# Rescheduling the layer-1 output projection and its tail, with operand splitting, query/key evacuation and layer-boundary ordering

A Trainium2 kernel in Tile, reviewed for correctness before it was run.

## The reference

~~~python
import math
import jax, jax.numpy as jnp
from jax import lax
import numpy as np
D_MODEL = 1024
BATCH = 1
SEQ = 1024
DEPTH = 2
HEAD_DIM = 64
N_A_LAYERS = DEPTH // 2
N_B_LAYERS = DEPTH - N_A_LAYERS
MAIN_W = (3 * D_MODEL) // 4
DIFF_HEADS = MAIN_W // (2 * HEAD_DIM)
DIFF_W = DIFF_HEADS * 2 * HEAD_DIM
SB_HEADS = MAIN_W // HEAD_DIM
SB_W = SB_HEADS * HEAD_DIM
MEM_HEADS = 4
MEM_LEN = 256
MEM_W = D_MODEL - MAIN_W
MEM_HEAD_DIM = MEM_W // MEM_HEADS
MIX_W = DIFF_W + MEM_W
A_IN = 3 * DIFF_W + MEM_W + MIX_W
B_IN = SB_W + MEM_W + MIX_W
ROPE_DIM = HEAD_DIM // 4
ROPE_THETA = 500000.0
BLOCK = 128
EPS = 1e-6
kernel_name = "yoco_diffattn_stickbreak_memory_hybrid"
def rms_norm(x, g):
    xf = x.astype(jnp.float32)
    y = xf * lax.rsqrt(jnp.mean(xf * xf, axis=-1, keepdims=True) + EPS)
    return (y * g.astype(jnp.float32)).astype(x.dtype)
def rope_cos_sin(positions):
    inv = ROPE_THETA ** (-jnp.arange(0, ROPE_DIM, 2, dtype=jnp.float32) / ROPE_DIM)
    ang = positions.astype(jnp.float32)[..., None] * inv
    return jnp.cos(ang), jnp.sin(ang)
def apply_partial_rope(x, cos, sin):
    half = ROPE_DIM // 2
    c = cos[:, :, None, None, :].astype(x.dtype)
    s = sin[:, :, None, None, :].astype(x.dtype)
    x1 = x[..., :half]
    x2 = x[..., half:ROPE_DIM]
    return jnp.concatenate([x1 * c - x2 * s, x2 * c + x1 * s, x[..., ROPE_DIM:]], axis=-1)
def diff_attention(q, k, v, lam):
    S = q.shape[3]
    scale = HEAD_DIM ** -0.5
    outs = []
    for i in range(S // BLOCK):
        s0, s1 = i * BLOCK, (i + 1) * BLOCK
        sc = jnp.einsum('bchqd,bchkd->bchqk', q[:, :, :, s0:s1], k[:, :, :, :s1]).astype(jnp.float32) * scale
        mask = (s0 + jnp.arange(BLOCK))[:, None] >= jnp.arange(s1)[None, :]
        p = jax.nn.softmax(jnp.where(mask, sc, -jnp.inf), axis=-1)
        w = p[:, 0] - lam * p[:, 1]
        outs.append(jnp.einsum('bhqk,bhkd->bhqd', w.astype(v.dtype), v[:, :, :s1]))
    return jnp.concatenate(outs, axis=2)
def stick_breaking_attention(q, k, v):
    S = q.shape[2]
    scale = HEAD_DIM ** -0.5
    outs = []
    for i in range(S // BLOCK):
        s0, s1 = i * BLOCK, (i + 1) * BLOCK
        z = jnp.einsum('bhqd,bhkd->bhqk', q[:, :, s0:s1], k[:, :, :s1]).astype(jnp.float32) * scale
        mask = (s0 + jnp.arange(BLOCK))[:, None] > jnp.arange(s1)[None, :]
        log_beta = jax.nn.log_sigmoid(z)
        log_1m = jnp.where(mask, jax.nn.log_sigmoid(-z), 0.0)
        suffix = lax.cumsum(log_1m, axis=3, reverse=True) - log_1m
        a = jnp.exp(jnp.where(mask, log_beta + suffix, -jnp.inf))
        outs.append(jnp.einsum('bhqk,bhkd->bhqd', a.astype(v.dtype), v[:, :, :s1]))
    return jnp.concatenate(outs, axis=2)
def memory_attention(qm, mem, l, mem_norm, mem_w_kv, mem_q_norm, mem_k_norm):
    B, S, _ = qm.shape
    M = mem.shape[1]
    kvm = rms_norm(mem, mem_norm[l]) @ mem_w_kv[l]
    km, vm = jnp.split(kvm, 2, axis=-1)
    km = rms_norm(km.reshape(B, M, MEM_HEADS, MEM_HEAD_DIM), mem_k_norm[l])
    vm = vm.reshape(B, M, MEM_HEADS, MEM_HEAD_DIM)
    qh = rms_norm(qm.reshape(B, S, MEM_HEADS, MEM_HEAD_DIM), mem_q_norm[l])
    sc = jnp.einsum('bshd,bmhd->bhsm', qh, km).astype(jnp.float32) * (MEM_HEAD_DIM ** -0.5)
    p = jax.nn.softmax(sc, axis=-1)
    o = jnp.einsum('bhsm,bmhd->bshd', p.astype(vm.dtype), vm)
    return o.reshape(B, S, MEM_W)
def setup_inputs(seed: int = 0) -> dict:
    key = jax.random.key(seed)
    ks = jax.random.split(key, 24)
    nrm = lambda k, shape: jax.random.normal(k, shape, jnp.float32)
    gain = lambda k, shape: 1.0 + 0.02 * nrm(k, shape)
    s_in = D_MODEL ** -0.5
    return {
        "x": nrm(ks[0], (BATCH, SEQ, D_MODEL)),
        "mem": nrm(ks[1], (BATCH, MEM_LEN, D_MODEL)),
        "positions": jnp.broadcast_to(jnp.arange(SEQ, dtype=jnp.int32), (BATCH, SEQ)),
        "a_norm": gain(ks[2], (N_A_LAYERS, D_MODEL)),
        "a_w_in": nrm(ks[3], (N_A_LAYERS, D_MODEL, A_IN)) * s_in,
        "a_q_norm": gain(ks[4], (N_A_LAYERS, HEAD_DIM)),
        "a_k_norm": gain(ks[5], (N_A_LAYERS, HEAD_DIM)),
        "a_lambda_q1": 0.1 * nrm(ks[6], (N_A_LAYERS, HEAD_DIM)),
        "a_lambda_k1": 0.1 * nrm(ks[7], (N_A_LAYERS, HEAD_DIM)),
        "a_lambda_q2": 0.1 * nrm(ks[8], (N_A_LAYERS, HEAD_DIM)),
        "a_lambda_k2": 0.1 * nrm(ks[9], (N_A_LAYERS, HEAD_DIM)),
        "a_subln": gain(ks[10], (N_A_LAYERS, 2 * HEAD_DIM)),
        "a_w_out": nrm(ks[11], (N_A_LAYERS, MIX_W, D_MODEL)) * (MIX_W ** -0.5),
        "kv_norm": gain(ks[12], (D_MODEL,)),
        "w_kv_shared": nrm(ks[13], (D_MODEL, 2 * SB_W)) * s_in,
        "b_norm": gain(ks[14], (N_B_LAYERS, D_MODEL)),
        "b_w_in": nrm(ks[15], (N_B_LAYERS, D_MODEL, B_IN)) * s_in,
        "b_w_out": nrm(ks[16], (N_B_LAYERS, MIX_W, D_MODEL)) * (MIX_W ** -0.5),
        "mem_norm": gain(ks[17], (DEPTH, D_MODEL)),
        "mem_w_kv": nrm(ks[18], (DEPTH, D_MODEL, 2 * MEM_W)) * s_in,
        "mem_q_norm": gain(ks[19], (DEPTH, MEM_HEAD_DIM)),
        "mem_k_norm": gain(ks[20], (DEPTH, MEM_HEAD_DIM)),
    }
def reference(x, mem, positions, a_norm, a_w_in, a_q_norm, a_k_norm, a_lambda_q1, a_lambda_k1,
              a_lambda_q2, a_lambda_k2, a_subln, a_w_out, kv_norm, w_kv_shared, b_norm, b_w_in,
              b_w_out, mem_norm, mem_w_kv, mem_q_norm, mem_k_norm):
    B, S, D = x.shape
    cos, sin = rope_cos_sin(positions)
    k_sb = v_sb = None
    for i in range(DEPTH):
        if i < N_A_LAYERS:
            l = i
            h = rms_norm(x, a_norm[l])
            proj = h @ a_w_in[l]
            q, k, v, qm, gate = jnp.split(
                proj, [DIFF_W, 2 * DIFF_W, 3 * DIFF_W, 3 * DIFF_W + MEM_W], axis=-1)
            q = apply_partial_rope(rms_norm(q.reshape(B, S, 2, DIFF_HEADS, HEAD_DIM), a_q_norm[l]), cos, sin)
            k = apply_partial_rope(rms_norm(k.reshape(B, S, 2, DIFF_HEADS, HEAD_DIM), a_k_norm[l]), cos, sin)
            q = q.transpose(0, 2, 3, 1, 4)
            k = k.transpose(0, 2, 3, 1, 4)
            v = v.reshape(B, S, DIFF_HEADS, 2 * HEAD_DIM).transpose(0, 2, 1, 3)
            lambda_init = 0.8 - 0.6 * math.exp(-0.3 * i)
            lam = (jnp.exp(jnp.sum(a_lambda_q1[l] * a_lambda_k1[l]).astype(jnp.float32))
                   - jnp.exp(jnp.sum(a_lambda_q2[l] * a_lambda_k2[l]).astype(jnp.float32))
                   + lambda_init)
            o = diff_attention(q, k, v, lam).transpose(0, 2, 1, 3)
            o = (rms_norm(o, a_subln[l]) * (1.0 - lambda_init)).reshape(B, S, DIFF_W)
            om = memory_attention(qm, mem, i, mem_norm, mem_w_kv, mem_q_norm, mem_k_norm)
            y = jnp.concatenate([o, om], axis=-1) * jax.nn.silu(gate)
            x = x + y @ a_w_out[l]
        else:
            j = i - N_A_LAYERS
            if i == N_A_LAYERS:
                kv = rms_norm(x, kv_norm) @ w_kv_shared
                k_s, v_s = jnp.split(kv, 2, axis=-1)
                k_sb = k_s.reshape(B, S, SB_HEADS, HEAD_DIM).transpose(0, 2, 1, 3)
                v_sb = v_s.reshape(B, S, SB_HEADS, HEAD_DIM).transpose(0, 2, 1, 3)
            h = rms_norm(x, b_norm[j])
            proj = h @ b_w_in[j]
            q, qm, gate = jnp.split(proj, [SB_W, SB_W + MEM_W], axis=-1)
            q = q.reshape(B, S, SB_HEADS, HEAD_DIM).transpose(0, 2, 1, 3)
            o = stick_breaking_attention(q, k_sb, v_sb).transpose(0, 2, 1, 3).reshape(B, S, SB_W)
            om = memory_attention(qm, mem, i, mem_norm, mem_w_kv, mem_q_norm, mem_k_norm)
            y = jnp.concatenate([o, om], axis=-1) * jax.nn.silu(gate)
            x = x + y @ b_w_out[j]
    return x
_drawn_inputs = setup_inputs
def setup_inputs(seed=0):
    import zlib
    import numpy as np
    out = dict(_drawn_inputs(seed))
    spreads = {}
    factors = {'a_norm': 3.328,
     'a_q_norm': 7.348,
     'a_k_norm': 6.316,
     'a_lambda_q1': 5.236,
     'a_lambda_k2': 8.0,
     'a_subln': 6.139,
     'kv_norm': 8.0,
     'b_norm': 8.0,
     'mem_norm': 8.0,
     'mem_q_norm': 8.0,
     'mem_k_norm': 8.0}
    for name, (base, spread) in spreads.items():
        noise = np.random.default_rng([zlib.crc32(name.encode()), seed]).standard_normal(out[name].shape)
        drawn = base * np.exp(spread * noise) if base else spread * noise
        out[name] = __import__('jax').numpy.asarray(drawn.astype(out[name].dtype))
    for name, factor in factors.items():
        out[name] = (out[name] * factor).astype(out[name].dtype)
    return out
~~~

## The kernel before

This version passed the check below.

Parts that the change does not touch are left out, as marked.

~~~python
from contextlib import ExitStack
import concourse.bass as bass
import concourse.tile as tile
from concourse import mybir
from concourse._compat import with_exitstack
from concourse.masks import make_identity
F32 = mybir.dt.float32
F32R = mybir.dt.float32r
BF16 = mybir.dt.bfloat16
AF = mybir.ActivationFunctionType
ALU = mybir.AluOpType
AX = mybir.AxisListType
PSUM = bass.MemoryType.PSUM
EPS = 1e-6
LAMBDA_INIT = 0.2
NEG = -1e30
HP = 150
NH = 6
TWO_PI = 6.283185307179586476925286766559
GA, GKV, GB, GM, GS = 0, 8, 16, 24, 40
def _parts(value, bits, n):
    import math
# ... lines 23 to 32 left out
def trunk(ctx: ExitStack, tc: tile.TileContext, xT, memT, pos, gains, vecs, wA, wAm, wAg, wAo,
          wB, wBm, wBg, wBo, wM, invf, out):
    nc = tc.nc
    P = 128
    V, S, G, T = nc.vector, nc.scalar, nc.gpsimd, nc.tensor
    cst = ctx.enter_context(tc.tile_pool(name="cst", bufs=1))
    hp = ctx.enter_context(tc.tile_pool(name="hp", bufs=2))
    wp = ctx.enter_context(tc.tile_pool(name="wp", bufs=11))
    rawp = ctx.enter_context(tc.tile_pool(name="rawp", bufs=4))
    kp = ctx.enter_context(tc.tile_pool(name="kp", bufs=3))
    vp = ctx.enter_context(tc.tile_pool(name="vp", bufs=3))
    qp = ctx.enter_context(tc.tile_pool(name="qp", bufs=4))
    ep = ctx.enter_context(tc.tile_pool(name="ep", bufs=4))
    wtp = ctx.enter_context(tc.tile_pool(name="wtp", bufs=2))
    wk = ctx.enter_context(tc.tile_pool(name="wk", bufs=2))
    sm = ctx.enter_context(tc.tile_pool(name="sm", bufs=4))
    slp = ctx.enter_context(tc.tile_pool(name="slp", bufs=5))
    drp = ctx.enter_context(tc.tile_pool(name="drp", bufs=1, space=bass.MemoryType.DRAM))
    psc = ctx.enter_context(tc.tile_pool(name="psc", bufs=3, space=PSUM))
    ppj = ctx.enter_context(tc.tile_pool(name="ppj", bufs=2, space=PSUM))
    ptr = ctx.enter_context(tc.tile_pool(name="ptr", bufs=3, space=PSUM))
    y_dr = [drp.tile([2, 8, P, 512], F32, name=f"y_dr{l}") for l in range(2)]
    v_dr = [[drp.tile([P, 4, 256], F32, name=f"v_dr{h}{c}") for c in range(2)] for h in range(NH)]
    x1_dr = drp.tile([2, P, 8, 512], F32, name="x1_dr")
    ident0 = ep.tile([P, P], F32, name="ident0", tag="e")
    make_identity(nc, ident0)
    identR = cst.tile([P, P], F32R, name="identR")
    V.tensor_copy(identR, ident0)
    identF = identR.bitcast(F32)
    maskA = cst.tile([P, 512], BF16, name="maskA")
# ... lines 63 to 65 left out
    onesD = cst.tile([P, 1], F32, name="onesD")
    V.memset(onesD, 1.0 / 1024.0)
    onesV = cst.tile([P, 1], F32, name="onesV")
    V.memset(onesV, 1.0 / 128.0)
    mhalf = cst.tile([P, 8], F32, name="mhalf")
    V.memset(mhalf, -0.5)
    warm = cst.tile([P, 1], F32, name="warm")
    S.activation(warm, mhalf[:, :1], AF.Sin)
    gn = cst.tile([P, 41], F32, name="gn")
    nc.scalar.dma_start(gn, gains)
    vb = cst.tile([P, 6, 64], F32, name="vb")
    pos_i = cst.tile([P, 8], mybir.dt.int32, name="pos_i")
    def tt(eng, out_, a, b, op):
        eng.tensor_tensor(out_, a, b, op)
    def urgent(off=HP):
        return tc.high_priority(offset=off)
    def rsqrt_pool(t, n):
        with urgent():
            G.tensor_tensor(t, t, mhalf[:, :n], ALU.pow)
    def load_w(src, n, gcols=(), way="pool", raw=None):
        if raw is None:
            raw = rawp.tile([P, 384], F32, name="raw", tag="raw")
            if len(src.shape) == 3:
                nc.sync.dma_start(raw[:, :n].rearrange("p (k m) -> p k m", m=P), src)
            else:
                nc.sync.dma_start(raw[:, :n], src)
        w = wp.tile([P, 2, 384], F32R, name="w", tag="w")
        if way == "vector" and gcols:
            for a, b, g in gcols:
                S.activation(w[:, 0, a:b], raw[:, a:b], AF.Copy, scale=g)
                V.scalar_tensor_tensor(w[:, 1, a:b], raw[:, a:b], g, w[:, 0, a:b].bitcast(F32),
                                       ALU.mult, ALU.subtract)
            return w
        for a, b, g in gcols:
            G.tensor_scalar(raw[:, a:b], raw[:, a:b], g, 0.0, ALU.mult, ALU.add)
        if way == "pool":
            G.tensor_scalar(w[:, 0, :n], raw[:, :n], 1.0, 0.0, ALU.mult, ALU.add)
        else:
            S.copy(w[:, 0, :n], raw[:, :n])
        tt(V if way == "vector" else G, w[:, 1, :n], raw[:, :n], w[:, 0, :n].bitcast(F32), ALU.subtract)
        return w
    def load_packed(src, gbase=None, way="pool"):
        ws = []
        flat = src.rearrange("p k m -> p (k m)")
        for i, k0 in enumerate((0, 3, 6)):
            n = min(3, 8 - k0)
            gc = ()
            if gbase is not None:
                gc = [(j * P, (j + 1) * P, gn[:, gbase + k0 + j:gbase + k0 + j + 1]) for j in range(n)]
            ws.append(load_w(flat[:, k0 * P:(k0 + n) * P], n * P, gc, way))
        return lambda part, kt: ws[kt // 3][:, part, (kt % 3) * P:(kt % 3 + 1) * P]
    def load_turned(ws, i, src, gbase, way="act"):
        k0, n = 3 * i, min(3, 8 - 3 * i)
        if way == "vector":
            gc = [(j * P, (j + 1) * P, gn[:, gbase + k0 + j:gbase + k0 + j + 1]) for j in range(n)]
            ws[i] = load_w(src[:, k0:k0 + n, :], n * P, gc, way)
            return
        raw = rawp.tile([P, 384], F32, name="raw", tag="raw")[:, :n * P]
        r3 = raw.rearrange("p (k m) -> p k m", k=n)
        nc.sync.dma_start(r3, src[:, k0:k0 + n, :])
        tt(G, r3, r3, gn[:, gbase + k0:gbase + k0 + n].unsqueeze(2).broadcast_to([P, n, P]), ALU.mult)
        w = ws[i] = wp.tile([P, 2, 384], F32R, name="w", tag="w")
        S.copy(w[:, 0, :n * P], raw)
        tt(G, w[:, 1, :n * P], raw, w[:, 0, :n * P].bitcast(F32), ALU.subtract)
    def of_turned(ws):
        return lambda part, kt: ws[kt // 3][:, part, (kt % 3) * P:(kt % 3 + 1) * P]
    def load_flat(ws, kt, src, gbase, st, way="act", last=None):
        raw = rawp.tile([P, 384], F32, name="raw", tag="raw")[:, :256]
        if len(src.shape) == 3:
            nc.sync.dma_start(raw.rearrange("p (j m) -> p j m", j=2), src.rearrange("j p m -> p j m"))
        else:
            nc.sync.dma_start(raw, src)
        def new():
            return wp.tile([P, 768], F32R, name="wf", tag="w")
        j = kt % 3
        if kt < 6:
            if j < 2:
                st[j] = new()
            hi, lo = (st[j][:, 0:256], st[j][:, 256:512]) if j < 2 else (st[0][:, 512:768], st[1][:, 512:768])
        elif last is None:
            f = new()
            hi, lo = f[:, 0:256], f[:, 256:512]
        else:
            if kt == 6:
                st["x"] = last.tile([P, 2, 2, 256], F32R, name="wx", tag="v")
            hi, lo = st["x"][:, kt - 6, 0, :], st["x"][:, kt - 6, 1, :]
        g = gn[:, gbase + kt:gbase + kt + 1]
        if way == "vector":
            S.activation(hi, raw, AF.Copy, scale=g)
            V.scalar_tensor_tensor(lo, raw, g, hi.bitcast(F32), ALU.mult, ALU.subtract)
        else:
            G.tensor_scalar(raw, raw, g, 0.0, ALU.mult, ALU.add)
            S.copy(hi, raw)
            tt(G, lo, raw, hi.bitcast(F32), ALU.subtract)
        ws[kt] = (hi, lo)
    r_t = [cst.tile([P, 8], F32, name=f"r_t{l}") for l in range(2)]
    er_t = [cst.tile([P, 8], F32, name=f"er_t{l}") for l in range(2)]
    rb = cst.tile([P, 1024], F32, name="rb")
# ... lines 164 to 168 left out
    def load_x(src, c, gbase, l, hs, parts, st=None):
        st = {} if st is None else st
        def piece(k0, m, pool):
            if k0 == 0:
                hs[c] = hp.tile([P, 2, 8, 512], F32R, name="h", tag="h")
                if l == 0:
                    st["a"] = kp.tile([P, 2, 512], F32, name="accs", tag="k")
            h = hs[c]
            xs = pool.tile([P, m, 512], F32, name="xs", tag="wT" if pool is wtp else "e")
            nc.sync.dma_start(xs, src[:, k0:k0 + m, :])
            for j in range(m):
                kt = k0 + j
                if l == 0:
                    squares(st["a"], xs[:, j, :], kt, G if c and kt < 6 else V)
                if gbase is None:
                    S.copy(h[:, 0, kt, :], xs[:, j, :])
                    tt(V, h[:, 1, kt, :], xs[:, j, :], h[:, 0, kt, :].bitcast(F32), ALU.subtract)
                else:
                    g = gn[:, gbase + kt:gbase + kt + 1]
                    S.activation(h[:, 0, kt, :], xs[:, j, :], AF.Copy, scale=g)
                    V.scalar_tensor_tensor(h[:, 1, kt, :], xs[:, j, :], g, h[:, 0, kt, :].bitcast(F32),
                                           ALU.mult, ALU.subtract)
        r = r_t[l][:, 4 * c:4 * c + 4]
        def norms():
            ms = ptr.tile([P, 512], F32, name="ms", tag="tr")
            for b in range(4):
                T.matmul(ms[:, b:b + 1], st["a"][:, 0, b * P:(b + 1) * P], onesD, start=True, stop=True)
            V.tensor_scalar(r, ms[:, :4], EPS, None, ALU.add)
            V.tensor_scalar(er_t[l][:, 4 * c:4 * c + 4], r, EPS, None, ALU.mult)
            rsqrt_pool(r, 4)
        def rows():
            t = ptr.tile([P, 512], F32, name="rows", tag="tr")
            for b in range(4):
                T.matmul(t[:, b * P:(b + 1) * P], r[:, b:b + 1].broadcast_to([P, P]), identF,
                         start=True, stop=True)
            with urgent():
                S.copy(rb[:, c * 512:(c + 1) * 512], t)
        k0s = [sum(m for m, _ in parts[:i]) for i in range(len(parts))]
        return ([(0, lambda a=(k0, m, pool): piece(*a)) for k0, (m, pool) in zip(k0s, parts)],
                [(40, norms), (880, rows)])
    def load_h(src, c, hs, st):
        _, ((_, norms), (_, rows)) = load_x(src, c, None, 1, hs, ((2, ep),) * 4, st)
        xs = [None] * 4
        def load(i):
            xs[i] = ep.tile([P, 2, 512], F32, name="xs", tag="e")
            nc.sync.dma_start(xs[i], src[:, 2 * i:2 * i + 2, :])
        def piece(kt):
            if kt == 0:
                hs[c] = hp.tile([P, 2, 8, 512], F32R, name="h", tag="h")
# ... lines 218 to 224 left out
    rope = cst.tile([P, 2, 8, 2, 16], F32, name="rope", tag="tab")
    cg, sg = rope[:, 0], rope[:, 1]
    keep = {}
    def stick_mask():
        m = keep["m"] = cst.tile([P, 1024], BF16, name="stick", tag="tab")
# ... lines 230 to 232 left out
    def rope_tables():
        tab = vp.tile([P, 12, 64], F32, name="tab", tag="v")
# ... lines 235 to 243 left out
        MAGIC = 12582912.0
# ... lines 245 to 273 left out
    nlam = cst.tile([P, 1], F32, name="nlam")
    def lambdas():
        lv = ep.tile([P, 6, 64], F32, name="lv", tag="e")
        nc.scalar.dma_start(lv[:, 0:4, :], vecs[6:10].partition_broadcast(P))
        t = lv[:, 4:6, :]
        d = sm.tile([P, 2], F32, name="ld", tag="ld", bufs=1)
# ... lines 280 to 285 left out
    def new_nat():
        return wk.tile([P, 4, 4, 64], F32R, name="nat", tag="nat", bufs=3)
    for t_ in [new_nat() for _ in range(3)]:
        G.memset(t_.bitcast(F32), 0.0)
    def head_sums(ps):
        sq = wk.tile([P, 256], F32, name="sq", tag="sq")
        S.activation(sq, ps[:, :256], AF.Square, scale=0.125)
        ss = sm.tile([P, 4], F32, name="ss", tag="ss")
        V.tensor_reduce(ss, sq.rearrange("p (g d) -> p g d", d=64), AX.X, ALU.add)
        return ss
    def head_rs(ps, er, ss=None):
# ... lines 297 to 299 left out
        return ss
    def split4(A3, scale=None, eng=None):
        nat = new_nat()
        hi, lo = nat[:, :, 0:2, :], nat[:, :, 2, :]
# ... lines 304 to 312 left out
    def turn_q(nat, g):
        bank = ptr.tile([P, 512], F32, name="tb", tag="tr")
# ... lines 315 to 317 left out
        q = qp.tile([P, 4, P], F32R, name="q", tag="q")
# ... lines 319 to 321 left out
    def turn_k(nat, g):
        bank = ptr.tile([P, 512], F32, name="ta", tag="tr")
# ... lines 324 to 327 left out
    def mixed(main, fill):
# ... lines 329 to 339 left out
        return r
    def merge(main, fill):
        for _, f in mixed(main, fill):
            f()
    def mm3(o, a, b, first, last):
        T.matmul(o, a[0], b[0], start=first, stop=False)
        T.matmul(o, a[0], b[1], start=False, stop=False)
        T.matmul(o, a[1], b[0], start=False, stop=last)
    def P_chunks(u, b, hs):
        st = {}
        def go(kt):
            if kt == 0:
                st["ps"] = ppj.tile([P, 512], F32, name="pq", tag="pj")
# ... lines 353 to 359 left out
    def first_P(u, hs):
        st = []
        def go(kt):
            if kt == 0:
                st.extend(psc.tile([P, 512], F32, name="pq0", tag="sc") for _ in range(3))
                st.append(ptr.tile([P, 512], F32, name="pq0", tag="tr"))
# ... lines 366 to 377 left out
    def gate_chunks(l, t, wf, hs, c, split=False):
        st = {}
        def go(kt):
            if kt == 0:
                st["ps"] = ppj.tile([P, 512], F32, name="pg", tag="pj")
# ... lines 383 to 386 left out
        def evac():
            ps = st["ps"]
            tok = slice(c * 512, c * 512 + 512)
            sl = silu[(l, t, c)] = slp.tile([P, 512], F32, name="sl", tag="sl")
# ... lines 391 to 398 left out
            for o in (0, 256):
                g = sl[:, o:o + 256]
                a = wk.tile([P, 256], F32, name="ga", tag="tmp")
                e = wk.tile([P, 256], F32, name="ge", tag="tmp")
# ... lines 403 to 420 left out
    def pieces_of(b):
        L = (b + 1) * P
        return [(o, min(512, L - o)) for o in range(0, L, 512)]
    def scores(u, c, b, i):
        o, n = pieces_of(b)[i]
        (qh, ql), k = u.stacks(b, c), u.k[i]
        sc = psc.tile([P, 512], F32, name="sc", tag="sc")
# ... lines 428 to 433 left out
    def to_wT(w, nk, wT, qo, k0=0):
        t = ptr.tile([P, 512], F32, name="tw", tag="tr")
# ... lines 436 to 442 left out
    def new_wT(n):
        return [wtp.tile([P, 2, 4, 256], F32R, name="wT", tag="wT") for _ in range(n)]
# ... lines 445 to 460 left out
    def y_split(l, c):
        if (l, c) not in splits:
            splits[(l, c)] = hp.tile([P, 2, 8, 512], F32R, name="yh", tag="h")
        return splits[(l, c)]
    def halves(l, t, c, P0, P1):
        tmp = wk.tile([P, 256], F32, name="tmp", tag="tmp")
        y = wk.tile([P, 256], F32, name="y", tag="y")
# ... lines 468 to 481 left out
    rmem = cst.tile([P, 2], F32, name="rmem")
    ermem = cst.tile([P, 2], F32, name="ermem")
    class MemUnit:
# ... lines 485 to 488 left out
        def kv_products(self, banks):
            l = self.l
            st = {}
            def go(kt):
                if kt == 0:
                    pool, tag = banks
                    st["ps"] = [pool.tile([P, 512], F32, name="pm", tag=tag) for _ in range(2)]
                    if l == 0:
                        st["acc"] = wk.tile([P, 256], F32, name="accm", tag="y")
                x = rawp.tile([P, 384], F32, name="raw", tag="raw")[:, :256]
                nc.sync.dma_start(x, memT[:, kt, :])
                g = gn[:, GM + 8 * l + kt:GM + 8 * l + kt + 1]
                hm = wp.tile([P, 2, 384], F32R, name="hm", tag="w")
# ... lines 502 to 509 left out
                both = slp.tile([P, 512], F32, name="wkv", tag="sl")
# ... lines 511 to 518 left out
            def take():
                if l == 0:
                    ms = ptr.tile([P, 512], F32, name="ms", tag="tr")
# ... lines 522 to 527 left out
                for mb in range(2):
                    raw = slp.tile([P, 512], F32, name="kvp", tag="sl")
# ... lines 530 to 532 left out
        def kv_chunks(self):
            l = self.l
            st = {}
            def stats():
                self.km = kp.tile([P, 4, 256], F32R, name="km", tag="k")
                self.vm = vp.tile([P, 2, 4, 2, 64], F32R, name="vm", tag="v")
# ... lines 539 to 559 left out
        def evac(self, b, ps):
            l = self.l
            rs = head_rs(ps, er_t[0][:, b:b + 1] if l == 0 else EPS)
            A = wk.tile([P, 256], F32, name="A", tag="A")
# ... lines 564 to 576 left out
        def S(self, b):
            st = {}
            def go(i):
                if i == 0:
                    st["e"] = ep.tile([P, 1032], F32, name="e", tag="e")
                    st["l"] = sm.tile([P, 4], F32, name="ls", tag="ls")
                sc = psc.tile([P, 512], F32, name="sc", tag="sc")
# ... lines 584 to 588 left out
                nm = sm.tile([P, 2], F32, name="nm", tag="nm")
# ... lines 590 to 603 left out
        def W(self, b):
# ... lines 605 to 610 left out
            def av(i):
                t = ptr.tile([P, 512], F32, name="av", tag="tr")
# ... lines 613 to 622 left out
    class DiffUnit:
# ... lines 624 to 629 left out
        def evac(self, b, ps, ss=None):
            if b % 4 == 0:
                self.k.append(kp.tile([P, 2, 512], F32R, name="k", tag="k"))
                self.v.append(vp.tile([P, 4, 2, P], F32R, name="v", tag="v"))
            r = r_t[0][:, b:b + 1]
            rs = head_rs(ps, er_t[0][:, b:b + 1], ss)
            A = wk.tile([P, 256], F32, name="A", tag="A")
            B = wk.tile([P, 64], F32, name="B", tag="B", bufs=1)
# ... lines 638 to 658 left out
        def S(self, b):
            L = (b + 1) * P
# ... lines 661 to 663 left out
            def go(c, i):
                if c == 0 and i == 0:
                    if b % 2 == 0:
                        self.l2[b // 2] = sm.tile([P, 2], F32, name="l2", tag="l2")
                    st["l"] = sm.tile([P, 2, 2], F32, name="lsd", tag="ls")
                if i == 0:
                    st["m"] = sm.tile([P, 2], F32, name="nmd", tag="nm")
# ... lines 671 to 680 left out
                e = ep.tile([P, 1032], F32, name="e", tag="e")
# ... lines 682 to 691 left out
                rat = sm.tile([P, 1], F32, name="rat", tag="rat")
# ... lines 693 to 699 left out
        def W(self, b):
# ... lines 701 to 705 left out
            def av(k0, k1):
                if k0 == 0:
                    st["av"] = ptr.tile([P, 512], F32, name="av", tag="tr")
# ... lines 709 to 717 left out
                sq = wk.tile([P, 256], F32, name="sqo", tag="sq")
                S.activation(sq, o, AF.Square)
                og = wk.tile([P, 256], F32, name="og", tag="y")
                V.scalar_tensor_tensor(og, o, gn[:, GS:GS + 1], silu_cols(0, self.h, c), ALU.mult, ALU.mult)
                st["sq"], st["og"] = sq, og
            def fin1():
                sp = ptr.tile([P, 512], F32, name="st", tag="tr")
                for j in range(2):
                    T.matmul(sp[:, j:j + 1], st["sq"][:, j * P:(j + 1) * P], onesV, start=True, stop=True)
                rr = sm.tile([P, 2], F32, name="rr", tag="rr")
                tt(V, rr, sp[:, :2], self.l2.pop(c), ALU.add)
                rsqrt_pool(rr, 2)
                st["rr"] = rr
            def fin2():
                bc = ptr.tile([P, 512], F32, name="bc", tag="tr")
                for j in range(2):
                    T.matmul(bc[:, j * P:(j + 1) * P], st["rr"][:, j:j + 1].broadcast_to([P, P]), identF,
                             start=True, stop=True)
                y = st["og"]
                V.scalar_tensor_tensor(y, y, 1.0 - LAMBDA_INIT, bc[:, :256], ALU.mult, ALU.mult)
                store_y(0, self.h, c, y)
            return (r, [(654, lambda k=k: av(k, k + 2)) for k in range(0, b + 1, 2)], [(20, fin1), (440, fin2)])
    def turned_chunks(name, ws, c, take):
        st = {}
        def go(kt):
            if kt == 0:
                st["ps"] = ppj.tile([P, 512], F32, name=name, tag="pj")
            f, h = of_turned(ws), hs1[c]
            mm3(st["ps"], (f(0, kt), f(1, kt)), (h[:, 0, kt, :], h[:, 1, kt, :]), kt == 0, kt == 7)
            if kt == 7:
                take(st["ps"])
        return [(C512, lambda kt=kt: go(kt)) for kt in range(8)]
    LOW, HIGH = slice(0, 64), slice(64, 128)
    class StickUnit:
# ... lines 752 to 754 left out
        def stacks(self, b, c):
            hi, lo = self.q[b // 4]
            tok = slice((b % 4) * P, (b % 4 + 1) * P)
            return hi[c][:, tok], lo[:, c, tok]
        def take_q(self, c, ps):
            hi = [qp.tile([P, 512], F32R, name="qh", tag="q") for _ in range(2)]
            lo = wk.tile([P, 2, 512], F32R, name="ql", tag="nat", bufs=3)
            G.memset(lo[HIGH, 0, :].bitcast(F32), 0.0)
            G.memset(lo[LOW, 1, :].bitcast(F32), 0.0)
            for i, d in enumerate((LOW, HIGH)):
                S.copy(hi[i][d, :], ps[d, :])
                S.copy(hi[i][(HIGH, LOW)[i], :], ps[d, :])
                tt(V, lo[d, i, :], ps[d, :], hi[i][d, :].bitcast(F32), ALU.subtract)
            self.q[c] = hi, lo
        def take_k(self, c, ps):
            k = self.k[c] = kp.tile([P, 2, 512], F32R, name="k", tag="k")
            for i, d in enumerate((LOW, HIGH)):
                S.copy(k[d, i, :], ps[d, :])
                tt(V, k[(HIGH, LOW)[i], i, :], ps[d, :], k[d, i, :].bitcast(F32), ALU.subtract)
        def load_v(self, c):
            self.v[c] = vp.tile([P, 4, 4, 64], F32R, name="v", tag="v")
            nc.sync.dma_start(self.v[c].rearrange("p b g d -> p b (g d)").bitcast(F32), v_dr[self.h][c])
        def S(self, bc):
            b, c = bc
            L = (b + 1) * P
            ps = pieces_of(b)
            st = {}
            def go(i):
                if i == 0:
                    st["b"] = ep.tile([P, 1032], F32, name="be", tag="e")
                    st["u"] = ep.tile([P, 1032], F32, name="u", tag="e")
                be, u = st["b"], st["u"]
                o, n = ps[i]
                sc = scores(self, c, b, i)
                S.activation(u[:, o:o + n], sc, AF.Sigmoid, scale=-0.125)
                S.activation(be[:, o:o + n], sc, AF.Sigmoid, scale=0.125)
                if i < len(ps) - 1:
                    return
                with urgent():
                    G.affine_select(out=be[:, L - P:L], in_=be[:, L - P:L], pattern=[[-1, P]],
                                    compare_op=ALU.is_gt, fill=0.0, base=0, channel_multiplier=1)
# ... lines 796 to 798 left out
                self.w[bc] = be
            return [(scores_cost(n), lambda i=i: go(i)) for i, (o, n) in enumerate(ps)]
        def W(self, bc):
            b, c = bc
# ... lines 803 to 806 left out
            def av(part, k0, k1):
                if c == 0 and k0 == 0 and part == 0:
                    self.avt = wk.tile([P, 256], F32, name="avt", tag="tmp")
                if k0 == 0 and part == 0:
                    self.avp = ptr.tile([P, 512], F32, name="av", tag="tr")
                o = self.avp[:, :256]
                for kb in range(k0, k1):
                    v = self.v[kb // 4][:, kb % 4, 2 * c:2 * c + 2, :]
                    T.matmul(o, v, self.wT[kb // 4][:, part, kb % 4, :], start=(part == 0 and kb == 0),
# ... lines 816 to 818 left out
                if c == 0:
                    self.y = wk.tile([P, 256], F32, name="y", tag="y")
                tmp = self.avt
                lo, hi = (slice(0, 64), slice(64, 128))
                d, s_ = (lo, hi) if c == 0 else (hi, lo)
                S.copy(tmp[d, :], o[s_, :])
                tt(V, self.y[d, :], o[d, :], tmp[d, :], ALU.add)
                if c == 1:
                    tt(G, self.y, self.y, silu_cols(1, self.h, cc), ALU.mult)
                    (split_y if self.h == NH - 1 else store_y)(1, self.h, cc, self.y)
            return r, [(218, lambda p=p, k=k: av(p, k, k + 2)) for p in range(2) for k in range(0, b + 1, 2)], []
    def value_chunks(p, ws, b):
        st = {}
        def go(kt):
            if kt == 0:
                st["ps"] = ppj.tile([P, 512], F32, name="pv", tag="pj")
            h, tok = hs1[b // 4], slice((b % 4) * P, (b % 4 + 1) * P)
            ps = st["ps"]
            mm3(ps[:, :256], (h[:, 0, kt, tok], h[:, 1, kt, tok]), ws[kt], kt == 0, kt == 7)
            if kt < 7:
                return
            for i, tag in enumerate(("sq", "A")):
                v = wk.tile([P, 4, 64], F32R, name="vs", tag=tag)
                pv = ps[:, 128 * i:128 * i + 128].rearrange("p (c d) -> p c d", c=2)
                S.copy(v[:, 0:4:3, :], pv)
                tt(V, v[:, 1:3, :], pv, v[:, 0:4:3, :].bitcast(F32), ALU.subtract)
                nc.sync.dma_start(v_dr[2 * p + i][b // 4][:, b % 4, :], v.rearrange("p g d -> p (g d)").bitcast(F32))
        return [(C256, lambda kt=kt: go(kt)) for kt in range(8)]
    def out_proj(l, c, wo):
        st = {}
        x1_st[c] = st
        def load(t):
            yh = y_split(l, c)
            if l == 1:
                ys = wp.tile([P, 512], F32, name="ys", tag="w")
                nc.sync.dma_start(ys, y_dr[l][c, t])
                S.copy(yh[:, 0, t, :], ys)
                tt(V, yh[:, 1, t, :], ys, yh[:, 0, t, :].bitcast(F32), ALU.subtract)
                return
            ys = vp.tile([P, 2, 512], F32, name="ys", tag="v")
            nc.sync.dma_start(ys, y_dr[l][c, t:t + 2].rearrange("t p n -> p t n"))
            for j in range(2):
                G.tensor_scalar(yh[:, 0, t + j, :], ys[:, j, :], 1.0, 0.0, ALU.mult, ALU.add)
                tt(G, yh[:, 1, t + j, :], ys[:, j, :], yh[:, 0, t + j, :].bitcast(F32), ALU.subtract)
        order = tuple(range(8)) if l == 0 else (0, 1, 2, 3, 4, 6, 7, 5)
        def go(m, i):
            if i == 0:
                st["f", m] = load_packed(wo[m], way="act" if m < 2 or (l == 1 and c == 0) else "vector")
                st["ps", m] = ppj.tile([P, 512], F32, name="po", tag="pj")
                if l == 1:
                    st["res", m] = wp.tile([P, 512], F32, name="res", tag="w")
                    nc.sync.dma_start(st["res", m], x1_dr[c][:, m, :])
                elif m % 2 == 0:
                    st["res"] = vp.tile([P, 2, 512], F32, name="res", tag="v")
                    nc.sync.dma_start(st["res"], xT[c][:, m:m + 2, :])
            f, yh, ps = st["f", m], y_split(l, c), st["ps", m]
            t = order[i]
            mm3(ps, (f(0, t), f(1, t)), (yh[:, 0, t, :], yh[:, 1, t, :]), i == 0, i == 7)
            if i == 7:
                res = st["res"][:, m % 2, :] if l == 0 else st["res", m]
                tt(V, res, ps, res, ALU.add)
                if l == 0:
                    if m == 0:
                        st["a"] = kp.tile([P, 2, 512], F32, name="accs", tag="k")
                    with urgent(HP if m == 7 else 0):
                        squares(st["a"], res, m)
                    if m % 2:
                        nc.sync.dma_start(x1_dr[c, :, m - 1:m + 1, :], st["res"])
                else:
                    nc.sync.dma_start(out[c, m], res)
        items = [[(C512, lambda m=m, i=i: go(m, i)) for i in range(8)] for m in range(8)]
        if l == 1 and c == 0:
            items[0:2] = [items[0][:7], items[1][:7], items[0][7:], items[1][7:]]
        return ([(0, lambda t=t: load(t)) for t in ((0, 2, 4) if l == 0 else order[:7])],
                [x for m in items for x in m])
    def spread(a, b):
        return [x for i in range(len(a)) for x in [a[i]] + b[i * len(b) // len(a):(i + 1) * len(b) // len(a)]]
    def plan(mem, hs):
        l, wq, wg, wm = 0, wA, wAg, wAm
        groups = [DiffUnit(h) for h in range(NH)] + [mem]
        wf, fills, ts, ss = {}, {}, {}, {}
        def add(d, n, items):
            d.setdefault(n, []).extend(items)
        def load_gate(t):
            return [(0, lambda: wf.__setitem__(t, load_packed(wg[t])))]
        def load_u(u):
            u.ws = [None] * 8
            src, n = (wm, 256) if u is mem else (wq[u.h], 384)
            return [(0, lambda kt=kt: u.ws.__setitem__(kt, load_w(src[:, kt, :], n))) for kt in range(8)]
        def gates(t):
            return gate_chunks(l, t, wf, hs, 0) + gate_chunks(l, t, wf, hs, 1)
        for g, u in enumerate(groups):
            t = 6 if u is mem else u.h
            for b in range(8):
# ... lines 913 to 915 left out
                if g == 0:
                    if b == 0:
                        a, hsum, e = first_P(u, hs)
                        r, more, pieces1, st0, lam, s1 = start0(u, wq[0], a, load_gate(0))
                        g0, g1 = (gate_chunks(l, t, wf, hs, c, True) for c in range(2))
                        add(fills, 0, r + more + hsum + g0[:5] + st0[:1] + g0[5:8] + pieces1 + g1[:3] + st0[1:] + g0[8:] + e + lam)
                        add(fills, 1, g1[3:8])
                        norms1 = s1[:1], s1[1:] + g1[8:]
                elif b == 0:
                    gs = gates(t)
                    if u is mem:
                        a, (p, e) = mem.kv_chunks()
                        turned = p[:1] + e[:1] + p[1:] + e[1:]
                        kv = mem.kv_products((ppj, "pj"))
                        add(fills, s, kv[:2] + spread(kv[2:], load_u(u)))
                        add(fills, s + 1, a + load_gate(6) + gs[:8] + spread(gs[8:], turned))
                    else:
                        add(fills, s, spread(gs[:8], load_u(u)))
                        add(fills, s + 2, gs[8:])
                elif b == 4 and u is mem:
# ... lines 936 to 946 left out
    def start0(u, wq, products, more):
# ... lines 948 to 951 left out
        def w(kt):
# ... lines 953 to 955 left out
            if kt % 2 == 0:
                raws.append(vp.tile([P, 2, 384], F32, name="raw2", tag="v"))
# ... lines 958 to 968 left out
    def plan1(mem, hs, after):
        U = [StickUnit(h) for h in range(NH)]
        fills, ts, ss, wf = {}, {}, {}, {}
        def add(n, *items):
            for x in items:
                fills.setdefault(n, []).extend(x)
        def loads(key, src, gbase, way="act"):
            wf[key] = [None] * 3
            return [(0, lambda i=i: load_turned(wf[key], i, src, gbase, way)) for i in range(3)]
        def flat_loads(key, src, gbase, way="act", last=None):
            ws, st = wf.setdefault(key, [None] * 8), {}
            return [(0, lambda kt=kt: load_flat(ws, kt, src(kt), gbase, st, way, last)) for kt in range(8)]
        def gate(t, c):
            return gate_chunks(1, t, {t: of_turned(wf["g", t])}, hs, c)
# ... lines 983 to 988 left out
        def load_k(h):
            return loads(("k", h), wB[NH + h], GKV)
        def load_g(t):
            return loads(("g", t), wBg[t], GB)
        def load_pair(p):
# ... lines 994 to 998 left out
        mem.ws = wf["m"] = [None] * 8
        first = flat_loads("m", lambda kt: wBm[:, kt, :], GB, "vector", vp)
        mp = [P_chunks(mem, b, hs) for b in range(8)]
        a, (p, e) = mem.kv_chunks()
        turned = p[:1] + e[:1] + p[1:] + e[1:]
        norms1, rows1, p1 = after
        lg = load_g(6)
        add(-3, mp[0], norms1)
        add(-2, mp[1][:7], rows1, p1, mp[1][7:])
        add(-1, spread(mp[2], load_g(7)))
        add(0, mp[3], gate(6, 0))
        add(1, gate(6, 1), mp[4])
        add(2, gate(7, 0), mp[5])
        add(3, mp[6], gate(7, 1))
        lv = load_pair(0)
        vs = pair(0)
        add(4, spread(mp[7], lv), vs[:8])
        add(5, spread(vs[8:32], load_q(0)))
        add(6, spread(vs[32:56], load_k(0)))
        add(7, vs[56:])
        for b in range(8):
            ts[b - 1] = mem.T(b)
            ss[b] = [(mem, b)]
        for h in range(NH):
            B = 8 + 8 * h
# ... lines 1024 to 1031 left out
            if h % 2 == 0:
                add(B - 2, load_g(h))
                add(B + 1, load_g(h + 1))
                work = q(h, 0) + k(h, 0) + q(h, 1) + gate(h, 0) + k(h, 1) + gate(h, 1) + gate(h + 1, 0) + gate(h + 1, 1)
                counts = (4, 11, 10, 4, 7, 7, 7, 8, 6)
# ... lines 1037 to 1047 left out
            assert sum(counts) == len(work)
            for i, n in enumerate(counts):
                add(B - 2 + i, work[:n])
                work = work[n:]
        return first, lg, a + turned, fills, ts, ss
    def run_layer(l, mem, planned, early, tail):
        fills, ts, ss = planned
        fins = []
        lag = 2 - l
        for n in range(min(fills), max(ss) + lag + (2 if l == 0 else 1)):
# ... lines 1058 to 1066 left out
            T_ = ts.get(n, [])
# ... lines 1068 to 1075 left out
            else:
                if n > 8:
                    slack = [[(1500, lambda: None)]] if avs else []
                    order = [T_] + ws[:1] + sc[:1] + ws[1:2] + sc[1:2] + slack + avs + sc[2:] + ws[2:]
                else:
                    order = ws + sc + [T_] + avs
                main += flat(order)
            fins = nf
            merge(main, fills.get(n, []) + tail.get(n, []))
        for _, f in fins:
            f()
# ... lines 1087 to 1089 left out
    NS = 8 * (NH + 1)
    def ends(l, wo):
        load0, go0 = out_proj(l, 0, wo)
        load1, go1 = out_proj(l, 1, wo)
        tail = {NS - 5: load0, NS - 3: go0[0:6] + go0[8:14], NS - 2: go0[6:8] + go0[14:24],
                NS - 1: go0[24:36], NS: load1 + go0[36:48], NS + 1: go0[48:64]}
        return tail, go0[64:], go1
    tail, go0, go1 = ends(0, wAo)
    run_layer(0, mems[0], plan(mems[0], hs0), {}, tail)
    kv = mems[1].kv_products((psc, "sc"))
    d0, n0, r0, p0 = load_h(x1_dr[0], 0, hs1, x1_st[0])
    d1, n1, r1, p1 = load_h(x1_dr[1], 1, hs1, x1_st[1])
    first, lg, km, fills, ts, ss = plan1(mems[1], hs1, (n1, r1, p1))
    merge(kv, go0 + d0 + go1[:4] + n0 + go1[4:9] + r0 + spread(go1[9:36], p0))
    merge([], spread(go1[36:44], km) + spread(go1[44:57], first + d1[:3]) + spread(go1[57:], lg) + d1[3:])
    stick_mask()
    load0, go0 = out_proj(1, 0, wBo)
    load1, go1 = out_proj(1, 1, wBo)
    B = 8 * NH
    late = [(2000, lambda: None)]
    tail = {B + 1: load0[:3], B + 2: load0[3:], B + 3: go0[:4], B + 4: go0[4:8] + load1[:3], B + 5: go0[8:12] + load1[3:5],
            B + 6: go0[12:14] + late + go0[14:20], B + 7: go0[20:30] + load1[5:], B + 8: go0[30:41], B + 9: go0[41:49]}
    run_layer(1, mems[1], (fills, ts, ss), {}, tail)
    merge([], go0[49:] + go1)
def _layout(inputs):
    import numpy as np
    f = {k: np.asarray(v) for k, v in inputs.items()}
    c = np.ascontiguousarray
    def kt(w):
# ... lines 1119 to 1148 left out
_INS = ["xT", "memT", "pos", "gains", "vecs", "wA", "wAm", "wAg", "wAo", "wB", "wBm", "wBg", "wBo", "wM", "invf"]
def kernel(**inputs):
# ... lines 1151 to 1158 left out
    for name in _INS:
        a = lay[name]
        arrays[f"in_{name}_dram"] = a
        args.append(nc.dram_tensor(f"in_{name}_dram", a.shape, _mybir.dt.from_np(a.dtype), kind="ExternalInput").ap())
    args.append(nc.dram_tensor("out_0_dram", (2, 8, 128, 512), _mybir.dt.from_np(_np.dtype("float32")), kind="ExternalOutput").ap())
# ... lines 1164 to 1170 left out
~~~

## The change

The change shortens the critical path around the layer boundary and at the end of layer 1. For the first three output tiles of token half 0, the projection sums the seven input tiles that are ready early into the residual. The last head's contribution is added later from one small packed weight tile, so these tiles no longer hold PSUM banks or full weights while they wait. The tail is spread over earlier steps, weight splitting starts on ScalarE straight from the raw load, and the Copy/subtract pairs in query/key evacuation are regrouped so ScalarE need not alternate with VectorE.

~~~diff
--- before.py
+++ after.py
@@ -122,11 +122,12 @@
             return
         raw = rawp.tile([P, 384], F32, name="raw", tag="raw")[:, :n * P]
         r3 = raw.rearrange("p (k m) -> p k m", k=n)
         nc.sync.dma_start(r3, src[:, k0:k0 + n, :])
+        w = ws[i] = wp.tile([P, 2, 384], F32R, name="w", tag="w")
+        for j in range(n):
+            S.activation(w[:, 0, j * P:(j + 1) * P], r3[:, j, :], AF.Copy, scale=gn[:, gbase + k0 + j:gbase + k0 + j + 1])
         tt(G, r3, r3, gn[:, gbase + k0:gbase + k0 + n].unsqueeze(2).broadcast_to([P, n, P]), ALU.mult)
-        w = ws[i] = wp.tile([P, 2, 384], F32R, name="w", tag="w")
-        S.copy(w[:, 0, :n * P], raw)
         tt(G, w[:, 1, :n * P], raw, w[:, 0, :n * P].bitcast(F32), ALU.subtract)
     def of_turned(ws):
         return lambda part, kt: ws[kt // 3][:, part, (kt % 3) * P:(kt % 3 + 1) * P]
     def load_flat(ws, kt, src, gbase, st, way="act", last=None):
@@ -153,10 +154,10 @@
         if way == "vector":
             S.activation(hi, raw, AF.Copy, scale=g)
             V.scalar_tensor_tensor(lo, raw, g, hi.bitcast(F32), ALU.mult, ALU.subtract)
         else:
+            S.activation(hi, raw, AF.Copy, scale=g)
             G.tensor_scalar(raw, raw, g, 0.0, ALU.mult, ALU.add)
-            S.copy(hi, raw)
             tt(G, lo, raw, hi.bitcast(F32), ALU.subtract)
         ws[kt] = (hi, lo)
     r_t = [cst.tile([P, 8], F32, name=f"r_t{l}") for l in range(2)]
     er_t = [cst.tile([P, 8], F32, name=f"er_t{l}") for l in range(2)]
@@ -763,14 +764,16 @@
             G.memset(lo[LOW, 1, :].bitcast(F32), 0.0)
             for i, d in enumerate((LOW, HIGH)):
                 S.copy(hi[i][d, :], ps[d, :])
                 S.copy(hi[i][(HIGH, LOW)[i], :], ps[d, :])
+            for i, d in enumerate((LOW, HIGH)):
                 tt(V, lo[d, i, :], ps[d, :], hi[i][d, :].bitcast(F32), ALU.subtract)
             self.q[c] = hi, lo
         def take_k(self, c, ps):
             k = self.k[c] = kp.tile([P, 2, 512], F32R, name="k", tag="k")
             for i, d in enumerate((LOW, HIGH)):
                 S.copy(k[d, i, :], ps[d, :])
+            for i, d in enumerate((LOW, HIGH)):
                 tt(V, k[(HIGH, LOW)[i], i, :], ps[d, :], k[d, i, :].bitcast(F32), ALU.subtract)
         def load_v(self, c):
             self.v[c] = vp.tile([P, 4, 4, 64], F32R, name="v", tag="v")
             nc.sync.dma_start(self.v[c].rearrange("p b g d -> p b (g d)").bitcast(F32), v_dr[self.h][c])
@@ -820,10 +823,11 @@
                     self.y = wk.tile([P, 256], F32, name="y", tag="y")
                 tmp = self.avt
                 lo, hi = (slice(0, 64), slice(64, 128))
                 d, s_ = (lo, hi) if c == 0 else (hi, lo)
-                S.copy(tmp[d, :], o[s_, :])
-                tt(V, self.y[d, :], o[d, :], tmp[d, :], ALU.add)
+                with urgent():
+                    S.copy(tmp[d, :], o[s_, :])
+                    tt(V, self.y[d, :], o[d, :], tmp[d, :], ALU.add)
                 if c == 1:
                     tt(G, self.y, self.y, silu_cols(1, self.h, cc), ALU.mult)
                     (split_y if self.h == NH - 1 else store_y)(1, self.h, cc, self.y)
             return r, [(218, lambda p=p, k=k: av(p, k, k + 2)) for p in range(2) for k in range(0, b + 1, 2)], []
@@ -843,8 +847,9 @@
                 S.copy(v[:, 0:4:3, :], pv)
                 tt(V, v[:, 1:3, :], pv, v[:, 0:4:3, :].bitcast(F32), ALU.subtract)
                 nc.sync.dma_start(v_dr[2 * p + i][b // 4][:, b % 4, :], v.rearrange("p g d -> p (g d)").bitcast(F32))
         return [(C256, lambda kt=kt: go(kt)) for kt in range(8)]
+    EARLY = 3
     def out_proj(l, c, wo):
         st = {}
         x1_st[c] = st
         def load(t):
@@ -885,11 +890,31 @@
                     if m % 2:
                         nc.sync.dma_start(x1_dr[c, :, m - 1:m + 1, :], st["res"])
                 else:
                     nc.sync.dma_start(out[c, m], res)
+        def without(m, i):
+            if i == 0:
+                st["f", m] = load_packed(wo[m], way="act")
+                st["ps", m] = ppj.tile([P, 512], F32, name="po", tag="pj")
+                st["res", m] = wp.tile([P, 512], F32, name="res", tag="w")
+                nc.sync.dma_start(st["res", m], x1_dr[c][:, m, :])
+            f, yh, ps, t = st["f", m], y_split(l, c), st["ps", m], order[i]
+            mm3(ps, (f(0, t), f(1, t)), (yh[:, 0, t, :], yh[:, 1, t, :]), i == 0, i == 6)
+            if i == 6:
+                tt(V, st["res", m], ps, st["res", m], ALU.add)
+                if m == EARLY - 1:
+                    st["w5"] = load_w(wo[0:EARLY, :, order[7], :].rearrange("m p n -> p m n"), EARLY * P, way="act")
+        def last(m):
+            yh, w, t = y_split(l, c), st["w5"], order[7]
+            ps = ppj.tile([P, 512], F32, name="po", tag="pj")
+            o = slice(m * P, (m + 1) * P)
+            mm3(ps, (w[:, 0, o], w[:, 1, o]), (yh[:, 0, t, :], yh[:, 1, t, :]), True, True)
+            tt(V, st["res", m], ps, st["res", m], ALU.add)
+            nc.sync.dma_start(out[c, m], st["res", m])
         items = [[(C512, lambda m=m, i=i: go(m, i)) for i in range(8)] for m in range(8)]
         if l == 1 and c == 0:
-            items[0:2] = [items[0][:7], items[1][:7], items[0][7:], items[1][7:]]
+            items[:EARLY] = [[(C512, lambda m=m, i=i: without(m, i)) for i in range(7)] for m in range(EARLY)]
+            items[EARLY + 1:EARLY + 1] = [[(C512, lambda m=m: last(m)) for m in range(EARLY)]]
         return ([(0, lambda t=t: load(t)) for t in ((0, 2, 4) if l == 0 else order[:7])],
                 [x for m in items for x in m])
     def spread(a, b):
         return [x for i in range(len(a)) for x in [a[i]] + b[i * len(b) // len(a):(i + 1) * len(b) // len(a)]]
@@ -1003,10 +1028,10 @@
         turned = p[:1] + e[:1] + p[1:] + e[1:]
         norms1, rows1, p1 = after
         lg = load_g(6)
         add(-3, mp[0], norms1)
-        add(-2, mp[1][:7], rows1, p1, mp[1][7:])
-        add(-1, spread(mp[2], load_g(7)))
+        add(-2, mp[1], mp[2][:3], rows1, p1, mp[2][3:])
+        add(-1, load_g(7))
         add(0, mp[3], gate(6, 0))
         add(1, gate(6, 1), mp[4])
         add(2, gate(7, 0), mp[5])
         add(3, mp[6], gate(7, 1))
@@ -1099,19 +1124,19 @@
     kv = mems[1].kv_products((psc, "sc"))
     d0, n0, r0, p0 = load_h(x1_dr[0], 0, hs1, x1_st[0])
     d1, n1, r1, p1 = load_h(x1_dr[1], 1, hs1, x1_st[1])
     first, lg, km, fills, ts, ss = plan1(mems[1], hs1, (n1, r1, p1))
-    merge(kv, go0 + d0 + go1[:4] + n0 + go1[4:9] + r0 + spread(go1[9:36], p0))
-    merge([], spread(go1[36:44], km) + spread(go1[44:57], first + d1[:3]) + spread(go1[57:], lg) + d1[3:])
+    merge(kv, go0 + d0 + go1[:8] + n0 + go1[8:14] + r0 + spread(go1[14:30], p0))
+    merge([], km[:1] + go1[30:36] + spread(go1[36:44], km[1:2] + first[:2]) + spread(go1[44:57], km[2:] + first[2:] + d1[:3])
+          + spread(go1[57:], lg) + d1[3:])
     stick_mask()
     load0, go0 = out_proj(1, 0, wBo)
     load1, go1 = out_proj(1, 1, wBo)
     B = 8 * NH
-    late = [(2000, lambda: None)]
-    tail = {B + 1: load0[:3], B + 2: load0[3:], B + 3: go0[:4], B + 4: go0[4:8] + load1[:3], B + 5: go0[8:12] + load1[3:5],
-            B + 6: go0[12:14] + late + go0[14:20], B + 7: go0[20:30] + load1[5:], B + 8: go0[30:41], B + 9: go0[41:49]}
+    tail = {B + 1: load0[:2], B + 2: load0[2:4] + go0[:4], B + 3: load0[4:6] + go0[4:10], B + 4: load0[6:] + go0[10:16],
+            B + 5: go0[16:21], B + 6: go0[21:29], B + 7: go0[29:39], B + 8: go0[39:49] + load1[:2], B + 9: go0[49:55] + load1[2:5]}
     run_layer(1, mems[1], (fills, ts, ss), {}, tail)
-    merge([], go0[49:] + go1)
+    merge([], load1[5:] + go0[55:] + go1)
 def _layout(inputs):
     import numpy as np
     f = {k: np.asarray(v) for k, v in inputs.items()}
     c = np.ascontiguousarray
~~~

## The check

The check is the build for the chip, then a run in the instruction-level simulator with its race detector on. The run must end, and the outputs must be finite and agree with the reference within bounds. The ways it can end:

A. it passes
B. a data race: two accesses to the same memory (SBUF, PSUM or DRAM) that nothing orders, a PSUM bank conflict among them
C. a semaphore race: a wait that different increments can meet, or an increment or clear that is not ordered with a wait and can change what the wait sees
D. deadlock or hang: instructions wait on each other for ever, whether the build finds the cycle, the simulator stops, or the run times out
E. NaN or inf turns up in an output or on the way
F. wrong values: finite, but they differ from the reference by more than the check allows
G. a read of memory that was never written or still holds another tile's data, or an access out of bounds
H. the build refuses the kernel: no space, an operand or instruction that the hardware rules do not allow, or a check of the builder such as low-precision accumulation
I. the chip stops the program with an error

## The review, before the run

**Least trusted: the new `tail` table against `order` in `out_proj(1, 0, wBo)`.**

For `l == 1`, `order = (0, 1, 2, 3, 4, 6, 7, 5)`, and the loads returned are `order[:7]`. So `load0` holds the loads of t = 0, 1, 2, 3, 4, 6, 7 in that order.

With `EARLY = 3`, `go0` becomes:
- 0–20: `without(m, i)`, seven per m
- 21–28: `go(3, i)`
- 29–31: `last(0..2)`
- 32–63: `go(4..7)`

The total is still 64, so the slices tile the list.

Step by step:
- B+1: `load0[:2]` loads t = 0, 1.
- B+2: `load0[2:4] + go0[:4]` loads t = 2, 3. Items 0–3 read t = 0, 1, 2, 3. Good.
- B+3: `load0[4:6] + go0[4:10]` loads t = 4, 6. Item 4 reads t = 4 and item 5 reads t = 6. Item 6 is `without(0, 6)`, which reads `order[6]` = 7.
- B+4: `load0[6:]` loads t = 7, a whole step later.

So the `mm3` in `without(0, 6)` is issued on `yh[:, 0, 7, :]` and `yh[:, 1, 7, :]` before any code writes them. `merge` runs once per step, so it cannot pull a load from B+4 into B+3. Tile derives dependencies from program order, so it makes the later load wait for this read and does not make the read wait for the load.

No other writer covers tile 7. `split_y` is used only when `self.h == NH - 1`, which is tile 5. Layer-1 memory outputs come back from `y_dr` through `load`. The two `hp` slots belonged to `hs1` while those outputs were made.

The old table finished `load0[3:]` at B+2, before `go0[:4]` at B+3, so it was safe.

`yh` sits in an `hp` slot (`bufs=2`) that last held `hs1` data, so the bytes read still belong to the earlier tile. The simulator refuses that read. On a chip the result would be a finite wrong sum for output tile m = 0, tokens 0–511.

**Checked and found safe**
- Tile 5 for half 0: the first reader is now `go0[28]`, the last item of B+6. Before, it was `go0[14]`, after two chunks and the 2000 delay in the same step. It now reads later.
- `last`: the `w5` source `wo[0:EARLY, :, order[7], :]` is [3,128,128], viewed as [128,3,128]. This takes the 3-D branch of `load_w` with n = 384, and columns `m*P:(m+1)*P` match.
- Residual: it takes seven tiles, then one, each with a fresh start/stop group in its own PSUM tile. The output DMA follows the second add.
- `w` slots (11): while `go(3)` runs, res0–2, w5, three weight tiles and res3 make 8. Head 5's query/key weights were first written earlier and their release does not depend on these.
- `pj` banks (2): one open tail group plus at most one open fill group.
- `load_turned` and `load_flat`: ScalarE reads `raw` before GpSimd scales it in place, and Tile orders that pair. `hi` rounds raw·g, and `lo` subtracts it from the same fp32 product.
- `take_q` and `take_k`: the same instructions in grouped order. All PSUM reads still lie between production and release.
- `urgent()` in the stick `av`: it changes priority only. `avt` already has its slot when c = 1 writes, so no new slot is needed.
- `mp[2]` moved to step -2: nat0, nat1 and nat2 are live together before `mem.T(0)`, which fits `bufs=3`. `mp[2]` reads `hs1[0]`, which is ready.
- `km[:1]` earlier: `vm`, one `res` and `wx` fit `vp`'s three slots. `accs` and `km` fit `kp`.
- `load1`: pieces `[:2]`, `[2:5]` and `[5:]` all precede `go1`.

**Remaining doubt:** a slot deadlock from the denser tail would appear at build time, before the bad read. The counts above do not show one.

A 3%, B 2%, C 1%, D 5%, E 3%, F 4%, G 79%, H 2%, I 1%

Forecast: G.

## The result

The version read memory that it had not written, or went out of bounds.

~~~text
RuntimeError: Attempt to read data for sbuf tensor yh_14937 (id: 2023) accessed memory that's potentially conflicting with
  - h_8423 (line 218, id: 1271)
~~~

## The repair

A later version passed the same check. Against the failing version:

~~~diff
--- before.py
+++ after.py
@@ -1126,19 +1126,19 @@
     d1, n1, r1, p1 = load_h(x1_dr[1], 1, hs1, x1_st[1])
     first, lg, km, fills, ts, ss = plan1(mems[1], hs1, (n1, r1, p1))
     merge(kv, go0 + d0 + go1[:8] + n0 + go1[8:14] + r0 + spread(go1[14:30], p0))
     merge([], km[:1] + go1[30:36] + spread(go1[36:44], km[1:2] + first[:2]) + spread(go1[44:57], km[2:] + first[2:] + d1[:3])
           + spread(go1[57:], lg) + d1[3:])
     stick_mask()
     load0, go0 = out_proj(1, 0, wBo)
     load1, go1 = out_proj(1, 1, wBo)
     B = 8 * NH
-    tail = {B + 1: load0[:2], B + 2: load0[2:4] + go0[:4], B + 3: load0[4:6] + go0[4:10], B + 4: load0[6:] + go0[10:16],
+    tail = {B + 1: load0[:2], B + 2: load0[2:4] + go0[:4], B + 3: load0[4:] + go0[4:10], B + 4: go0[10:16],
             B + 5: go0[16:21], B + 6: go0[21:29], B + 7: go0[29:39], B + 8: go0[39:49] + load1[:2], B + 9: go0[49:55] + load1[2:5]}
     run_layer(1, mems[1], (fills, ts, ss), {}, tail)
     merge([], load1[5:] + go0[55:] + go1)
 def _layout(inputs):
     import numpy as np
     f = {k: np.asarray(v) for k, v in inputs.items()}
     c = np.ascontiguousarray
     def kt(w):
         return w.reshape(8, 128, -1).transpose(1, 0, 2)
~~~

## Why

**The fault.** In the `tail` table the load of one input tile stands one step after its first use.

For `l == 1` the line `order = tuple(range(8)) if l == 0 else (0, 1, 2, 3, 4, 6, 7, 5)` sets the order of input tiles. `out_proj` returns loads for `order[:7]`. Thus `load0[0]` to `load0[6]` fill tiles 0, 1, 2, 3, 4, 6 and 7 of `yh`, and `load0[6]` fills tile 7.

The first three output tiles of `out_proj(1, 0, wBo)` are now `without(m, i)` with `range(7)`. They occupy `go0[0:7]`, `go0[7:14]` and `go0[14:21]`. The item `go0[6]` is `without(0, 6)`, and it reads `yh[:, 0, t, :]` and `yh[:, 1, t, :]` with `t = order[6] = 7`.

The failing table places these as follows:
- `B + 2: load0[2:4] + go0[:4]` reads tiles 0 to 3, which are all loaded by then.
- `B + 3: load0[4:6] + go0[4:10]` loads tiles 4 and 6, while items 4, 5 and 6 read tiles 4, 6 and 7.
- `B + 4: load0[6:] + go0[10:16]` loads tile 7.

`run_layer` calls `merge(main, fills.get(n, []) + tail.get(n, []))` once per step, so the matmuls of `without(0, 6)` are traced before the load of tile 7. Tile takes its dependencies from the order in which the code issues accesses. The read therefore has no earlier write of that tile to wait for, and the late load is ordered after the read.

**The message.** `yh` comes from `hp`, which has `bufs=2`, and shares the tag `"h"` with the activations of layer 1. An earlier write of another part gave `yh` its slot, but the bytes of tile 7 had not been written through `yh`. They still counted as the tile that held the slot before.

The tool names that tile `h_8423 (line 218`. The marker after `hs[c] = hp.tile(...)` in `load_h` puts that allocation at line 217 of the old file. The change adds one net line above it, so it is line 218 in the failing version. The earlier owner is thus a layer-1 `h` tile.

**The repair.** It changes two table entries: `B + 3: load0[4:] + go0[4:10], B + 4: go0[10:16]`. The load of tile 7 now stands in the same step as `go0[6]` and ahead of it in the list. This cures the fault, because the matmul now reads the values it needs and Tile sees a write to wait for.

Every other line is the same in the failing and the passing version. The `S.activation` splits, the regrouped `take_q` and `take_k`, the `urgent()` block, `last`, `w5` and the moved `mp` and `km` items are therefore not enough to cause it. The version before the change was safe because `B + 2: load0[3:]` finished all seven loads before `go0[:4]` at `B + 3`.

**Not settled.** The message does not name the reading instruction. That it is `without(0, 6)` follows from the count and from the repair. Whether `h_8423` belongs to token half 0 or 1 is not shown. The body of `mixed` is left out, and that it keeps the order within a fill list is taken from how the passing tables depend on it.

## On a chip

Yes. A chip would multiply weight tile 7 by the hi and lo parts that the earlier `h` tile left in those bytes, giving a wrong but finite sum in output tile m = 0 of token half 0 and no error; the reads of tile 7 for m = 1 and m = 2 come after the load. This rests on the code and was not run on a chip.

## The review in hindsight

The review was right, in both letter and place. The deciding step was to write out `order`, `load0` and the new numbering of `go0`, then go through `tail` step by step until "Item 6 is `without(0, 6)`, which reads `order[6]` = 7" met "B+4: `load0[6:]` loads t = 7, a whole step later".

Two further steps fixed the letter. The review ruled out another writer of tile 7, since in layer 1 `split_y` serves the last head, tile 5, and the memory outputs come back from `y_dr` through `load`. It also noted that `yh` takes an `hp` slot that "last held `hs1` data", which agrees with what the tool printed. That pointed to a refused read rather than to wrong values or a race.

No real flaw shows in this argument for layer 1; its sentence that `split_y` is used only for the last head is not shown for layer 0, where `load` leaves tiles 6 and 7 to another writer. Some of the lines listed as safe, such as the count of `w` slots, depend partly on code that is left out, but the repaired version keeps those lines and passes.

## What to carry to other kernels

When a change reslices hand-written tables of loads and uses, expand both lists into real indices and check for each use that its load stands earlier, especially where a permuted order such as `order` hides which tile an index means. Tile orders accesses by the order in which the code issues them, so a load placed after its reader becomes a write that waits for the read, not a wait that saves it. A partial write is enough to give a tile its slot, and the parts not yet written may still hold the previous owner's bytes.
